# A change to a kernel

A Trainium2 kernel in Tile. Each change is traced through the code before it is run; then its result is given, and at the end why.

## The inputs

From the reference program:

~~~python
D_MODEL = 1024
BATCH = 1
SEQ = 256
DEPTH = 2
GRID_W = 64
CTX_LEN = 256
N_MOD = 9
D_FF = 2816
NA_HEADS = 8
NA_HEAD_DIM = 64
NA_WIDTH = NA_HEADS * NA_HEAD_DIM
NA_KH = 8
NA_KW = 16
POOL_WINDOWS = (2, 4, 8, 16)
POOL_GROUPS = len(POOL_WINDOWS)
POOL_WIDTH = D_MODEL - NA_WIDTH
POOL_GROUP_DIM = POOL_WIDTH // POOL_GROUPS
EVEN_IN_WIDTH = 3 * NA_WIDTH + POOL_WIDTH
EVEN_MIX_WIDTH = NA_WIDTH + POOL_WIDTH
CONV_WIDTH = D_MODEL
CONV_K = 3
N_EVEN = (DEPTH + 1) // 2
N_ODD = DEPTH // 2
RMS_EPS = 1e-6
NEG_INF = -1e30
kernel_name = "hybrid_natten_pool_shortconv_dit"
_drawn_inputs = setup_inputs
def setup_inputs(seed: int = 0) -> dict:
    key = jax.random.key(seed)
    ks = jax.random.split(key, 18)
    D = D_MODEL
    def nrm(k, shape, s):
        return jax.random.normal(k, shape, jnp.float32) * s
    return {
        "x": nrm(ks[0], (BATCH, SEQ, D), 1.0),
        "c": nrm(ks[1], (BATCH, D), 1.0),
        "ctx": nrm(ks[2], (BATCH, CTX_LEN, D), 1.0),
        "c_ctx": nrm(ks[3], (D,), 1.0),
        "mod_w": nrm(ks[4], (DEPTH, D, N_MOD * D), 0.5 * D ** -0.5),
        "mod_b": nrm(ks[5], (DEPTH, N_MOD * D), 0.01),
        "norm_g": 1.0 + nrm(ks[6], (DEPTH, 3, D), 0.02),
        "ffn_w13": nrm(ks[7], (DEPTH, 2, D, 2 * D_FF), D ** -0.5),
        "ffn_w2": nrm(ks[8], (DEPTH, 2, D_FF, D), D_FF ** -0.5),
        "even_w_in": nrm(ks[9], (N_EVEN, D, EVEN_IN_WIDTH), D ** -0.5),
        "even_w_out": nrm(ks[10], (N_EVEN, EVEN_MIX_WIDTH, D), EVEN_MIX_WIDTH ** -0.5),
        "na_rpb": nrm(ks[11], (N_EVEN, NA_HEADS, 2 * NA_KH - 1, 2 * NA_KW - 1), 0.1),
        "pool_w": nrm(ks[12], (N_EVEN, POOL_GROUPS, POOL_GROUP_DIM, POOL_GROUP_DIM), POOL_GROUP_DIM ** -0.5),
        "pool_scale": 1.0 + nrm(ks[13], (N_EVEN, POOL_WIDTH), 0.1),
        "conv_w_in": nrm(ks[14], (N_ODD, D, 3 * CONV_WIDTH), D ** -0.5),
        "conv_w": nrm(ks[15], (N_ODD, CONV_K, CONV_WIDTH), CONV_K ** -0.5),
        "conv_w_out": nrm(ks[16], (N_ODD, CONV_WIDTH, D), CONV_WIDTH ** -0.5),
        "final_g": 1.0 + nrm(ks[17], (D,), 0.02),
    }
def setup_inputs(seed=0):
    import zlib
    import numpy as np
    out = dict(_drawn_inputs(seed))
    spreads = {}
    factors = {'mod_b': 3.06, 'norm_g': 3.816, 'na_rpb': 8.0, 'final_g': 2.892}
    for name, (base, spread) in spreads.items():
        noise = np.random.default_rng([zlib.crc32(name.encode()), seed]).standard_normal(out[name].shape)
        drawn = base * np.exp(spread * noise) if base else spread * noise
        out[name] = jnp.asarray(drawn.astype(out[name].dtype))
    for name, factor in factors.items():
        out[name] = (out[name] * factor).astype(out[name].dtype)
    return out
~~~

## The kernel

This version passes the check below. Parts that the changes do not touch are left out, as marked.

~~~python
from collections import deque
from contextlib import ExitStack
import concourse.bass as bass
import concourse.tile as tile
from concourse import mybir
from concourse._compat import with_exitstack
from concourse.masks import make_identity
F32 = mybir.dt.float32
F32R = mybir.dt.float32r
BF16 = mybir.dt.bfloat16
I32 = mybir.dt.int32
AF = mybir.ActivationFunctionType
ALU = mybir.AluOpType
AX = mybir.AxisListType
P = 128
MANUAL = {mybir.EngineType.Activation, mybir.EngineType.DVE, mybir.EngineType.PE, mybir.EngineType.SP}
D = 1024
KD = D // P
T = 256
TC = 256
DFF = 2816
NF = DFF // P
HALF = NF // 2
NATIVE = 6
NH = 8
DH = 64
GW = 64
KW = 16
RPB_R = 15
RPB_C = 31
WINDOWS = (2, 4, 8, 16)
EPS = 1e-6
NEG = -1e30
URGENT = 400
RATE_FIRST = (3.3, 1.5)
RATE_FFN = (0.66, 0.7)
RATE_CONV = 0.6
CH = 8
OPERAND = 4160
C_MODB = 0
C_G = 144
C_FG = 192
C_PS = 200
C_CW = 204
C_C = 228
NCOL = 244
def out_order(n, late):
    early = [(d, k) for d in range(n) for k in range(KD) if k != late] + [(d, late) for d in range(n)]
    return early + [(d, k) for d in range(n, KD) for k in range(KD)]
EVEN_OUT = (4, 3)
ODD_OUT = (3, 7)
class Stream:
    def __init__(self, nc, raw_pool, split_pool, wst, load_ahead, split_ahead):
        self.nc, self.wst, self.total = nc, wst, 2 * wst.shape[0]
        self.raw_pool, self.split_pool = raw_pool, split_pool
        self.la, self.sa = load_ahead, split_ahead
        self.loaded = self.done = self.used = 0
        self.raw, self.parts = {}, {}
        self.blk = 0
    def raw_tile(self, i):
        self.raw[i] = self.raw_pool.tile([P, 2, D], F32, tag="raw", name=f"raw{i}")
        return self.raw[i]
    def part_tiles(self, c):
        self.parts[c] = tuple(
            self.split_pool.tile([P, CH, P], F32R, tag=t, name=f"{t}{c}") for t in ("whi", "wlo")
        )
        return self.parts[c]
    def load(self):
        while self.loaded * 2 < min(self.total, self.done + self.la):
            i = self.loaded
            self.nc.sync.dma_start(self.raw_tile(i), self.wst[i])
            self.loaded += 1
# ... lines 73 to 85 left out
    def at_chunk(self):
        return self.blk % CH == 0
    def block(self):
        if self.at_chunk():
            self.run = self.get()
        j = self.blk % CH
        self.blk += 1
        return self.run[0][:, j, :], self.run[1][:, j, :]
@with_exitstack
def hybrid_trunk_kernel(ctx: ExitStack, tc: tile.TileContext, xc, cols_d, modw, wst, poolw_d,
                        rpb, notok_d, rcnt_d, out):
    nc = tc.nc
    lead = ctx.enter_context(tc.tile_pool(name="lead", bufs=1))
    nc.vector.memset(lead.tile([P, 32], F32, name="lead"), 0.0)
    wp_raw = ctx.enter_context(tc.tile_pool(name="wraw", bufs=3))
    wp_s = ctx.enter_context(tc.tile_pool(name="wsplit", bufs=4))
    mp = ctx.enter_context(tc.tile_pool(name="mod", bufs=2))
    cp = ctx.enter_context(tc.tile_pool(name="const", bufs=1))
    xp = ctx.enter_context(tc.tile_pool(name="stream", bufs=1))
    tp = ctx.enter_context(tc.tile_pool(name="tmp", bufs=2))
    ps2 = ctx.enter_context(tc.tile_pool(name="ps2", bufs=3, space=bass.MemoryType.PSUM))
    ps1 = ctx.enter_context(tc.tile_pool(name="ps1", bufs=2, space=bass.MemoryType.PSUM))
    def pair(name):
        return ps2.tile([P, 2, 512], F32, tag="pair", name=name)
    def single(name):
        return ps1.tile([P, 512], F32, tag="single", name=name)
    W = Stream(nc, wp_raw, wp_s, wst, 6, 3)
    cols = cp.tile([P, NCOL], F32, name="cols")
    nc.sync.dma_start(cols, cols_d)
    ident = cp.tile([P, P], F32, name="ident")
    make_identity(nc, ident)
    ones = cp.tile([P, 1], F32, name="ones")
    nc.vector.memset(ones, 1.0)
    eps_t = cp.tile([P, 1], F32, name="eps")
    nc.vector.memset(eps_t, EPS)
    warm = cp.tile([P, 4], F32, name="warm")
    nc.vector.memset(warm, 1.0)
    rs2 = cp.tile([P, 2, 258], F32, name="rs2")
    nc.vector.memset(rs2[:, :, 256:258], 1.0)
    xl_all = xp.tile([P, KD, T], F32, name="xl_all")
    xl_t = [xl_all[:, d, :] for d in range(KD)]
    def root_next():
        tc.keep_in_program_order(nc.scalar.activation(warm[:, 1:2], warm[:, 0:1], AF.Sqrt))
    cvec = cp.tile([P, 2, D], F32, name="cvec")
    sc = cp.tile([P, 16], F32, name="sc")
    def spread_c():
        nc.scalar.activation(sc, cols[:, C_C : C_C + 16], AF.Silu)
        root_next()
        for r in range(4):
            pt = single(f"pcv{r}")
            for j in range(4):
                nc.tensor.transpose(
                    pt[:, j * P : j * P + P], sc[:, 4 * r + j : 4 * r + j + 1].to_broadcast([P, P]), ident
                )
            o = cvec[:, r // 2, r % 2 * 512 : r % 2 * 512 + 512]
            if r < 2:
                nc.vector.tensor_copy(o, pt)
            else:
                nc.scalar.copy(o, pt)
    mcol = {}
    gcol = {}
    for l in range(2):
        for s in range(3):
            mcol[l, s, 0] = cp.tile([P, 24], F32, name=f"m{l}{s}")
            gcol[l, s, 0] = cp.tile([P, KD], F32, name=f"g{l}{s}")
    for s in range(2):
        mcol[0, s, 1] = cp.tile([P, 24], F32, name=f"mc0{s}")
        gcol[0, s, 1] = cp.tile([P, KD], F32, name=f"gc0{s}")
    def mod_load(l, s, i):
        raw = mp.tile([P, 2, D], F32, tag="modraw", name=f"mr{l}{s}{i}")
        nc.sync.dma_start(raw, modw[l, s * 12 + i])
        return raw
    def mod_half(l, s, i, q, h, raw):
        j = (i, 8 + i)[h] if i < 8 else 16 + 2 * (i - 8) + h
        m = mcol[l, s, q]
        junk = mp.tile([P, D], BF16, tag="junk", name=f"jk{l}{s}{i}{q}{h}", bufs=1)
        b = C_MODB + 72 * l + 24 * s + j
        nc.vector.tensor_tensor_reduce(
            out=junk, in0=raw[:, h, :], in1=cvec[:, q, :], scale=1.0,
            scalar=cols[:, b : b + 1], op0=ALU.mult, op1=ALU.add,
            accum_out=m[:, j : j + 1],
        )
        if h == 1 and i < 8:
            g0 = C_G + 24 * l + 8 * s + i
            nc.vector.scalar_tensor_tensor(
                gcol[l, s, q][:, i : i + 1], m[:, 8 + i : 9 + i], 1.0,
                cols[:, g0 : g0 + 1], ALU.add, ALU.mult,
            )
        elif i >= 8 and s != 1:
            nc.vector.tensor_scalar_mul(m[:, j : j + 1], m[:, j : j + 1], 0.5)
    def mod_cols(l, s, i, q, raw):
        for h in range(2):
            mod_half(l, s, i, q, h, raw)
# ... lines 179 to 182 left out
    def mod_next():
        l, s, i, conds = todo.popleft()
        raw = mod_load(l, s, i)
        with tc.issue_after(W.last):
            for q in conds:
                mod_cols(l, s, i, q, raw)
    def mod_credit(columns):
        have[0] += columns
        while todo and have[0] >= 2 * len(todo[0][3]):
            have[0] -= 2 * len(todo[0][3])
            mod_next()
    def need_mods(l, s, lo, hi):
        while any(t[:2] == (l, s) and lo <= t[2] < hi for t in todo):
            mod_next()
    neg = cp.tile([P, 1, 1], F32, name="neg")
    nc.gpsimd.memset(neg, NEG)
    roots = [cp.tile([P, 5], F32, name=f"root{i}") for i in range(2)]
    def mm3(out, w, x, first, last):
        (wh, wl), (xh, xl) = w, x
        nc.tensor.matmul(out, wh, xh, start=first, stop=False)
        nc.tensor.matmul(out, wh, xl, start=False, stop=False)
        nc.tensor.matmul(out, wl, xh, start=False, stop=last)
    class Rstd:
        def __init__(self, sums, n, name, after, q=0):
            self.n, self.name, self.after, self.q = n, name, after, q
            self.pt = single(f"pn{name}")
            for b in range(n // P):
                for i, a in enumerate(sums):
                    nc.tensor.matmul(
                        self.pt[:, b : b + 1], a[:, b * P : b * P + P], ones,
                        start=i == 0, stop=i == len(sums) - 1,
                    )
        def root(self):
            with tc.high_priority(offset=URGENT):
                nb = self.n // P
                self.r = r = roots[self.q]
                nc.scalar.activation(r[:, 0:nb], self.pt[:, 0:nb], AF.Sqrt, bias=eps_t[:, 0:1], scale=1.0 / D)
                nc.vector.reciprocal(r[:, 0:nb], r[:, 0:nb])
            return self
        def rows(self):
            n = self.n
            for b in range(n // P):
                nc.tensor.transpose(
                    self.pt[:, b * P : b * P + P], self.r[:, b : b + 1].to_broadcast([P, P]), ident
                )
            return self.pt[:, 0:n].rearrange("p (a b) -> p a b", b=T)
        def spread(self):
            with tc.high_priority(offset=URGENT):
                nc.scalar.copy(rs2[:, self.q : self.q + self.n // T, 0:256], self.rows())
                if self.after is not None:
                    nc.scalar.activation(self.r[:, 4:5], self.r[:, 0:1], self.after)
    class Act:
        def __init__(self, l, s, xs):
            need_mods(l, s, 0, 8)
            self.l, self.s, self.xs, self.name = l, s, xs, f"{l}{s}"
            self.hi, self.lo = (
                xp.tile([P, OPERAND], F32R, tag=t, name=f"{t}{l}{s}")[:, 0 : KD * 516].rearrange(
                    "p (k q t) -> p k q t", k=KD, q=2)
                for t in ("ah", "al")
            )
            self.acc = tp.tile([P, 2, T], F32, tag="acc", name=f"acc{l}{s}", bufs=1)
            for q in range(len(xs)):
                sh = mcol[l, s, q][:, 0:8].unsqueeze(2).to_broadcast([P, KD, 2])
                h = self.hi[:, :, q, 256:258]
                nc.scalar.copy(h, sh)
                nc.vector.tensor_tensor(self.lo[:, :, q, 256:258], sh, h.bitcast(F32), ALU.subtract)
        def feed(self, d, q=0):
            with tc.high_priority(offset=URGENT):
                x = self.xs[q][d]
                g = gcol[self.l, self.s, q][:, d : d + 1]
                h = self.hi[:, d, q, 0:256]
                acc = self.acc[:, q, :]
                sq = acc if d == 0 else tp.tile(
                    [P, T], F32, tag=f"sq{q}", name=f"sq{self.name}{q}{d}", bufs=2 - q
                )
                nc.scalar.activation(h, x, AF.Copy, scale=g)
                nc.vector.scalar_tensor_tensor(
                    self.lo[:, d, q, 0:256], x, g, h.bitcast(F32), ALU.mult, ALU.subtract
                )
                nc.scalar.activation(sq, x, AF.Square)
                if d:
                    nc.vector.tensor_tensor(acc, acc, sq, ALU.add)
        def rstd(self, after):
            n = 256 * len(self.xs)
            return Rstd([self.acc.rearrange("p a b -> p (a b)")[:, 0:n]], n, self.name, after)
        def x(self, k, q):
            return self.hi[:, k, q, :], self.lo[:, k, q, :]
    class Final:
        def __init__(self):
            self.acc = tp.tile([P, 2, T], F32, tag="acc", name="accf", bufs=1)
            self.xg = xp.tile([P, KD, T], F32, tag="ah", name="xg")
        def feed(self, d):
            x, acc = xl_t[d], self.acc[:, 0, :]
            sq = acc if d == 0 else tp.tile([P, T], F32, tag="sq0", name=f"sqf{d}")
            nc.scalar.activation(sq, x, AF.Square)
            nc.scalar.activation(self.xg[:, d, :], x, AF.Copy, scale=cols[:, C_FG + d : C_FG + d + 1])
            if d == KD - 1:
                self.sums = [acc, sq]
            elif d:
                nc.vector.tensor_tensor(acc, acc, sq, ALU.add)
    def proj(pt, q, w, act, streams, ks):
        for st in streams:
            for k in ks:
                mm3(pt[:, q + st, 0:258], (w[0][:, k, :], w[1][:, k, :]), act.x(k, st), k == 0, k == KD - 1)
    def ffn_first():
        with tc.tile_pool(name="g0", bufs=1) as gp:
            xc_all = gp.tile([P, KD, T], F32, name="xc_all")
            xc_t = [xc_all[:, d, :] for d in range(KD)]
            gh = [gp.tile([P, 512], F32R, name=f"gh{f}") for f in range(HALF)]
            gl = [gp.tile([P, 512], F32R, name=f"gl{f}") for f in range(HALF)]
            xh, xl = (
                xp.tile([P, OPERAND], F32R, tag=t, name=n)[:, 0 : KD * 512].rearrange("p (k t) -> p k t", k=KD)
# ... lines 295 to 297 left out
            def mod_load_half(k, h):
                if h == 0:
                    raws[k] = mp.tile([P, 2, D], F32, tag="modraw", name=f"mr00{k}")
                nc.sync.dma_start(raws[k][:, h, :], modw[0, k, :, h, :])
            def load_chunk(k):
                if k % 2 == 0:
                    W.raw_tile(k // 2)
                nc.sync.dma_start(W.raw[k // 2][:, k % 2, :], wst[k // 2, :, k % 2, :])
            def squares(q, xs_all, eng):
                ts = []
                for h in range(2):
                    t = wp_s.tile([P, 4, T], F32, tag=("whi", "wlo")[h], name=f"sq4{q}{h}")
# ... lines 310 to 320 left out
            def unit(k, q):
                if q == 0:
                    xn[k] = gp.tile([P, 2, T], F32, tag="xn", name=f"xn{k}", bufs=3)
                x = (xl_t, xc_t)[q][k]
                nc.vector.tensor_tensor(xn[k][:, q, :], x, rs2[:, q, 0:256], ALU.mult)
            def modulated(k):
                for q in range(2):
                    g, sh = gcol[0, 0, q][:, k : k + 1], mcol[0, 0, q][:, k : k + 1]
                    h = xh[:, k, q * 256 : q * 256 + 256]
                    nc.scalar.activation(h, xn[k][:, q, :], AF.Identity, bias=sh, scale=g)
                for q in range(2):
                    g, sh = gcol[0, 0, q][:, k : k + 1], mcol[0, 0, q][:, k : k + 1]
                    nc.scalar.activation(xn[k][:, q, :], xn[k][:, q, :], AF.Identity, bias=sh, scale=g)
            def low_part(k):
                nc.vector.tensor_tensor(
                    xl[:, k, 0:512], xn[k].rearrange("p a b -> p (a b)"),
                    xh[:, k, 0:512].bitcast(F32), ALU.subtract,
                )
            def split_hi(k):
                src = W.raw[k // 2][:, k % 2, NATIVE * P :]
                hi = W.part_tiles(k)[0]
                nc.scalar.copy(hi.rearrange("p a b -> p (a b)")[:, NATIVE * P :], src)
            def split_lo(k):
                src = W.raw[k // 2][:, k % 2, NATIVE * P :]
                hf, lf = (t.rearrange("p a b -> p (a b)")[:, NATIVE * P :] for t in W.parts[k])
                nc.vector.tensor_tensor(lf, src, hf.bitcast(F32), ALU.subtract)
            def finish(f, pt):
                i = f % HALF
                s = gp.tile([P, 512], F32, tag="s", name=f"s{f}", bufs=2)
                nc.scalar.activation(s, pt[0], AF.Silu)
                nc.vector.tensor_tensor(s, s, pt[1], ALU.mult)
                nc.scalar.copy(gh[i], s)
                nc.vector.tensor_tensor(gl[i], s, gh[i].bitcast(F32), ALU.subtract)
            def xk(k):
                return xh[:, k, 0:512], xl[:, k, 0:512]
            with tc.manual_schedule(engines=MANUAL):
# ... lines 357 to 387 left out
                for k in range(KD):
                    first, last = k == 0, k == KD - 1
                    if k + 2 < KD:
                        for h in range(2):
                            mod_load_half(k + 2, h)
                        load_chunk(k + 2)
                    if not last:
                        for q in range(2):
                            unit(k + 1, q)
# ... lines 397 to 402 left out
                        if k + 2 < KD:
                            mod_cols(0, 0, k + 2, 1, raws[k + 2])
                    wh, wl = W.parts.pop(k)
                    wf = W.raw[k // 2][:, k % 2, :]
                    f32 = xn[k].rearrange("p a b -> p (a b)")
                    for j in range(NATIVE):
                        nc.tensor.matmul(pts[j], wf[:, j * P : j * P + P], f32, start=first, stop=last)
                    for j in range(NATIVE, 8):
                        mm3(pts[j], (wh[:, j, :], wl[:, j, :]), xk(k), first, last)
            W.loaded, W.done, W.used = KD // 2, KD, KD
            W.load()
            for j in range(4):
                finish(j, pts[2 * j : 2 * j + 2])
            nxt = None
            for half in range(2):
                for f in range(4 if half == 0 else HALF, HALF if half == 0 else NF):
                    pa = pair(f"pa{f}")
                    pt = [pa[:, 0, :], pa[:, 1, :]]
                    for ab in range(2):
                        wh, wl = W.get()
                        for k in range(KD):
                            mm3(pt[ab], (wh[:, k, :], wl[:, k, :]), xk(k), k == 0, k == KD - 1)
                    finish(f, pt)
                    mod_credit(RATE_FIRST[0])
                if half == 0:
                    need_mods(0, 0, 8, 12)
                else:
                    root_next()
                    nxt = Act(0, 1, (xl_t, xc_t))
                for d in range(KD):
                    pt = single(f"py{half}{d}")
                    for i in range(HALF):
                        if W.at_chunk():
                            mod_credit(RATE_FIRST[1])
                        mm3(pt, W.block(), (gh[i], gl[i]), i == 0, i == HALF - 1)
                    for q, xs in ((0, xl_t), (1, xc_t)):
                        nc.vector.scalar_tensor_tensor(
                            xs[d], pt[:, q * 256 : q * 256 + 256], mcol[0, 0, q][:, 16 + d : 17 + d], xs[d],
                            ALU.mult, ALU.add,
                        )
                        if half == 1:
                            nxt.feed(d, q)
            return nxt
    def residual(pt, d, l, s):
        with tc.high_priority(offset=URGENT):
            nc.vector.scalar_tensor_tensor(
                xl_t[d], pt[:, 0:256], mcol[l, s, 0][:, 16 + d : 17 + d], xl_t[d], ALU.mult, ALU.add,
            )
    def scaled(pt, rs, n, pool, name):
        t = pool.tile([P, 544], F32, tag="t", name=f"t{name}", bufs=2)[:, 0:516].rearrange("p (a b) -> p a b", a=2)
        if n:
            nc.vector.tensor_tensor(t[:, 0:n, :], pt[:, 0:n, 0:258], rs, ALU.mult)
        else:
            nc.vector.tensor_tensor(t[:, 0, :], pt[:, 0:258], rs, ALU.mult)
        return t
    def lat2(rs):
        return rs[:, 0:1, :].to_broadcast([P, 2, 258])
    def even_mixer(act):
        with tc.tile_pool(name="mix", bufs=2) as ap_:
            mh = ap_.tile([P, KD, T], F32R, name="mh", bufs=1)
            ml = ap_.tile([P, KD, T], F32R, name="ml", bufs=1)
            u = ap_.tile([P, 4, T + 16], F32, tag="th", name="u")
            nc.gpsimd.memset(u, 0.0)
            notok = ap_.tile([P, 1, GW], I32, name="notok", bufs=1)
            nc.sync.dma_start(notok[:, 0, :], notok_d)
            rc = ap_.tile([P, 4, T], F32, tag="tl", name="rc")
            nc.sync.dma_start(rc, rcnt_d.partition_broadcast(P))
            pw = ap_.tile([P, 4, P], F32, tag="sm", name="pw", bufs=4)
            nc.sync.dma_start(pw, poolw_d)
            pwh = ap_.tile([P, 4, P], F32R, name="pwh", bufs=1)
            pwl = ap_.tile([P, 4, P], F32R, name="pwl", bufs=1)
            def pw_split():
                nc.scalar.copy(pwh, pw)
                nc.vector.tensor_tensor(pwl, pw, pwh.bitcast(F32), ALU.subtract)
            def load_bias(i):
                b = ap_.tile([P, 2, 2, 4, GW], F32, tag="bias", name=f"bias{i}")
                for r in range(4):
                    for h in range(2):
                        src = bass.AP(
                            rpb.tensor,
                            rpb.offset + (2 * i + h) * RPB_R * RPB_C + (7 - r) * RPB_C - 48,
                            [[1, GW], [RPB_C, 4], [1, GW]],
                        )
                        nc.sync.dma_start(b[(r % 2) * GW : (r % 2) * GW + GW, r // 2, h], src)
                return b
            def bias_mask(b):
                bf = b.rearrange("p a h k w -> p (a h k) w")
                nc.vector.copy_predicated(
                    bf, notok.to_broadcast([P, 16, GW]), neg.to_broadcast([P, 16, GW])
                )
            u_pairs = []
            def project_u(j):
                pt = pair(f"pu{j}")
                for h in range(2):
                    proj(pt, h, W.get(), act, (0,), range(KD))
                u_pairs.append(pt)
            def u_finish(j):
                t = scaled(u_pairs[j], lat2(rs2), 2, ap_, f"u{j}")
                for h in range(2):
                    nc.vector.tensor_scalar_add(
                        u[:, 2 * j + h, 8 : 8 + T], t[:, h, 0:256], t[:, h, 256:257]
                    )
            def pool_means():
                def add(o, a, b):
                    nc.gpsimd.tensor_tensor(o, a, b, ALU.add)
                s2 = ap_.tile([P, 4, T + 16], F32, tag="th", name="s2")
                s4 = ap_.tile([P, 2, T + 16], F32, name="s4", bufs=1)
                pd = ap_.tile([P, 4, T], F32, tag="tl", name="pd")
                add(pd[:, 0], u[:, 0, 7 : 7 + T], u[:, 0, 8 : 8 + T])
                add(s2[:, 1:4, 0:271], u[:, 1:4, 0:271], u[:, 1:4, 1:272])
                add(pd[:, 1], s2[:, 1, 6 : 6 + T], s2[:, 1, 8 : 8 + T])
                add(s4[:, :, 0:268], s2[:, 2:4, 0:268], s2[:, 2:4, 2:270])
                add(pd[:, 2], s4[:, 0, 4 : 4 + T], s4[:, 0, 8 : 8 + T])
                add(s2[:, 0, 0:264], s4[:, 1, 0:264], s4[:, 1, 4:268])
                add(pd[:, 3], s2[:, 0, 0:T], s2[:, 0, 8 : 8 + T])
                nc.gpsimd.tensor_tensor(pd, pd, rc, ALU.mult)
                nc.gpsimd.tensor_tensor(pd, pd, u[:, :, 8 : 8 + T], ALU.subtract)
                return pd
            pdh, pdl = mh[:, 4:8, :], ml[:, 4:8, :]
            def pool_split(pd):
                nc.scalar.copy(pdh, pd)
                nc.vector.tensor_tensor(pdl, pd, pdh.bitcast(F32), ALU.subtract)
            def pool_map():
                pts = [single(f"pp{g2}") for g2 in range(2)]
                for g in range(4):
                    mm3(pts[g // 2][:, g % 2 * 256 : g % 2 * 256 + 256], (pwh[:, g, :], pwl[:, g, :]),
                        (pdh[:, g, :], pdl[:, g, :]), True, True)
                for g in range(4):
                    src = pts[g // 2][:, g % 2 * 256 : g % 2 * 256 + 256]
                    pcol = cols[:, C_PS + g : C_PS + g + 1]
                    nc.scalar.activation(mh[:, 4 + g, :], src, AF.Copy, scale=pcol)
                    nc.vector.scalar_tensor_tensor(
                        ml[:, 4 + g, :], src, pcol, mh[:, 4 + g, :].bitcast(F32), ALU.mult, ALU.subtract,
                    )
            qs, ks_, vs, held = {}, {}, {}, {}
            def put(name, i, t, n):
                h = ap_.tile([P, n * T], F32R, tag=f"{name}h", name=f"{name}h{i}")
                l = ap_.tile([P, n * T], F32R, tag=f"{name}l", name=f"{name}l{i}")
                for q in range(n):
                    c = slice(q * T, q * T + T)
                    nc.scalar.activation(h[:, c], t[:, q, 0:256], AF.Identity, bias=t[:, q, 256:257])
                for q in range(n):
                    c = slice(q * T, q * T + T)
                    nc.vector.scalar_tensor_tensor(
                        l[:, c], t[:, q, 0:256], t[:, q, 256:257], h[:, c].bitcast(F32), ALU.add, ALU.subtract
                    )
                return h, l
            def q_finish(i):
                with tc.high_priority(offset=URGENT):
                    t = scaled(held["q", i], rs2[:, 0, :], 0, ap_, f"q{i}")
                    qs[i] = put("q", i, t, 1)
            def k_finish(i):
                with tc.high_priority(offset=URGENT):
                    t = scaled(held["k", i], rs2, 2, ap_, f"k{i}")
                    ks_[i] = put("k", i, t, 2)
            def v_finish(i):
                with tc.high_priority(offset=URGENT):
                    vs[i] = t = ap_.tile([P, 544], F32, tag="t", name=f"tv{i}", bufs=2)[:, 0:516].rearrange(
                        "p (a b) -> p a b", a=2)
                    for q in range(2):
                        nc.vector.tensor_tensor(t[:, q, :], held["v", i][q], rs2[:, q, :], ALU.mult)
                    for q in range(2):
                        nc.vector.tensor_scalar_add(t[:, q, 0:256], t[:, q, 0:256], t[:, q, 256:257])
            def proj1(pt, w, ks):
                for k in ks:
                    mm3(pt[:, 0:258], (w[0][:, k, :], w[1][:, k, :]), act.x(k, 0), k == 0, k == KD - 1)
            def v_turn(i):
                vt = vs[i]
                pt = single(f"pvt{i}")
                for c in range(4):
                    nc.tensor.transpose(pt[:, c * P : c * P + P], vt[:, c // 2, c % 2 * P : c % 2 * P + P], ident)
                vh = ap_.tile([P, 512], F32R, tag="vh", name=f"vh{i}", bufs=1)
                vl = ap_.tile([P, 512], F32R, tag="vl", name=f"vl{i}", bufs=1)
                nc.scalar.copy(vh, pt)
                nc.vector.tensor_tensor(vl, pt, vh.bitcast(F32), ALU.subtract)
                return vh, vl
            def scores(i, b):
                (qh, ql), (kh_, kl_) = qs[i], ks_[i]
                sms, sts, pts = {}, {}, []
                for h in range(2):
                    pt = pair(f"ps{i}{h}")
                    pts.append(pt)
                    r = slice(h * DH, h * DH + DH)
                    for qt in range(2):
                        c = slice(qt * P, qt * P + P)
                        mm3(pt[:, qt, :], (qh[r, c], ql[r, c]), (kh_[r, :], kl_[r, :]), True, True)
                        sm = ap_.tile([P, 512], F32, tag="sm", name=f"sm{i}{h}{qt}", bufs=4)
                        st = ap_.tile([P, 3], F32, tag="st", name=f"st{i}{h}{qt}", bufs=4)
                        sms[h, qt], sts[h, qt] = sm, st
                def top(h, pt):
                    for qt in range(2):
                        nc.scalar.activation(sms[h, qt][:, 256:512], pt[:, qt, 256:512], AF.Copy, scale=DH**-0.5)
                    for qt in range(2):
                        nc.vector.scalar_tensor_tensor(
                            sms[h, qt][:, 0:256].rearrange("p (k w) -> p k w", w=GW),
                            pt[:, qt, 0:256].rearrange("p (k w) -> p k w", w=GW), DH**-0.5,
                            b[:, qt, h, :, ::-1], ALU.mult, ALU.add,
                        )
                        nc.vector.tensor_reduce(sts[h, qt][:, 0:1], sms[h, qt], AX.X, ALU.max, negate=True)
                def power(h):
                    for qt in range(2):
                        sm, st = sms[h, qt], sts[h, qt]
                        nc.scalar.activation(sm, sm, AF.Exp, bias=st[:, 0:1], accum_out=st[:, 1:2])
                def weights(h):
                    for qt in range(2):
                        st, sm = sts[h, qt], sms[h, qt]
                        nc.vector.reciprocal(st[:, 2:3], st[:, 1:2])
                        nc.vector.tensor_scalar_mul(sm, sm, st[:, 2:3])
                return [[sms[h, 0], sms[h, 1]] for h in range(2)], lambda h: top(h, pts[h]), power, weights
            def turn(i, h, probs):
                th = ap_.tile([P, 4 * T + 64], F32R, tag="th", name=f"th{i}{h}")[:, 0 : 4 * T].rearrange(
                    "p (c t) -> p c t", c=4)
                tl = ap_.tile([P, 4, T], F32R, tag="tl", name=f"tl{i}{h}")
                pt = pair(f"pT{i}{h}")
                for qt in range(2):
                    for c in range(4):
                        nc.tensor.transpose(pt[:, qt, c * P : c * P + P], probs[qt][:, c * P : c * P + P], ident)
                return th, tl, pt
            def turn_finish(th, tl, pt):
                for qt in range(2):
                    src = pt[:, qt, :].rearrange("p (c t) -> p c t", t=P)
                    o = slice(qt * P, qt * P + P)
                    nc.scalar.copy(th[:, :, o], src)
                    nc.vector.tensor_tensor(tl[:, :, o], src, th[:, :, o].bitcast(F32), ALU.subtract)
            def weigh(i, turned, v):
                vh, vl = v
                pt = pair(f"po{i}")
                for h in range(2):
                    th, tl, _ = turned[h]
                    for c in range(4):
                        s = slice(c * P, c * P + P)
                        mm3(pt[:, h, 0:256], (vh[:, s], vl[:, s]), (th[:, c, :], tl[:, c, :]), c == 0, c == 3)
                return pt
            def weigh_finish(i, pt):
                for h in range(2):
                    r = slice(h * DH, h * DH + DH)
                    nc.scalar.copy(mh[r, i, :], pt[r, h, 0:256])
                    nc.vector.tensor_tensor(ml[r, i, :], pt[r, h, 0:256], mh[r, i, :].bitcast(F32), ALU.subtract)
            wq, wk = W.get(), W.get()
            held["q", 0], held["k", 0] = single("pq0"), pair("pk0")
            for ks in (range(KD - 1), range(KD - 1, KD)):
# ... lines 644 to 660 left out
            u_finish(1)
            pd = pool_means()
            bias_mask(bias[0])
            def proj_v(i, w):
                held["v", i] = []
                for q in range(2):
                    pt = single(f"pv{i}{q}")[:, 0:258]
                    for k in range(KD):
                        mm3(pt, (w[0][:, k, :], w[1][:, k, :]), act.x(k, q), k == 0, k == KD - 1)
                    held["v", i].append(pt)
            for i in range(4):
# ... lines 672 to 675 left out
                if i + 1 < 4:
# ... lines 677 to 691 left out
                    for t in tn:
                        turn_finish(*t)
                    k_finish(i + 1)
                    proj_v(i + 1, wv)
                    po = weigh(i, tn, v)
                    v_finish(i + 1)
                    weigh_finish(i, po)
                    bias_mask(bias[i + 1])
                    if i == 0:
                        pool_split(pd)
                    if i == 1:
                        pool_map()
                else:
                    a2 = Act(0, 2, (xl_t,))
                    need_mods(0, 1, 8, 12)
                    proj_out = OutProj(mh, ml, 0, a2, EVEN_OUT)
                    top(0)
                    top(1)
                    power(0)
                    power(1)
                    root_next()
                    weights(0)
                    weights(1)
                    proj_out.early(0)
                    proj_out.early(1)
                    tn = [turn(i, h, pr[h]) for h in range(2)]
                    for t in tn:
                        turn_finish(*t)
                    proj_out.early(2)
                    proj_out.early(3)
                    po = weigh(i, tn, v)
                    weigh_finish(i, po)
                    proj_out.rest()
            return a2
    class OutProj:
        def __init__(self, xh, xl, l, nxt, order):
            self.x, self.l, self.nxt, (self.n, self.late) = (xh, xl), l, nxt, order
            self.order = out_order(*order)
            self.pts = {}
        def block(self, d, k, first, last):
            assert (d, k) == self.order.pop(0)
            xh, xl = self.x
            mm3(self.pts[d][:, 0:256], W.block(), (xh[:, k, :], xl[:, k, :]), first, last)
        def early(self, d):
            if d < 2:
                self.pts[d] = single(f"pwo{self.l}{d}")
            else:
                if d == 2:
                    self.both = pair(f"pwo{self.l}2")
                self.pts[d] = self.both[:, d - 2, :]
            for k in range(KD):
                if k != self.late:
                    self.block(d, k, k == 0, False)
        def rest(self):
            for d in range(self.n):
                self.block(d, self.late, False, True)
                self.done(d)
            for d in range(self.n, KD):
                self.pts[d] = single(f"pwo{self.l}{d}")
                for k in range(KD):
                    self.block(d, k, k == 0, k == KD - 1)
                self.done(d)
        def done(self, d):
            residual(self.pts[d], d, self.l, 1)
            self.nxt.feed(d)
    def ffn(act, l, s, gp, nxt_of, rate1, rate2):
        gh = [gp.tile([P, T], F32R, tag=f"gh{f}", name=f"gh{l}{s}_{f}") for f in range(NF)]
        gl = [gp.tile([P, T], F32R, tag=f"gl{f}", name=f"gl{l}{s}_{f}") for f in range(NF)]
        def finish(f, pt):
            t = scaled(pt, lat2(rs2), 2, gp, f"f{l}{s}{f}")
            sl = gp.tile([P, T], F32, tag="sl", bufs=2, name=f"sl{l}{s}{f}")
            nc.scalar.activation(sl, t[:, 0, 0:256], AF.Silu, bias=t[:, 0, 256:257])
            nc.vector.scalar_tensor_tensor(sl, t[:, 1, 0:256], t[:, 1, 256:257], sl, ALU.add, ALU.mult)
            nc.scalar.copy(gh[f], sl)
            nc.vector.tensor_tensor(gl[f], sl, gh[f].bitcast(F32), ALU.subtract)
        for f in range(NF):
            pt = pair(f"pf{l}{s}{f}")
            if f == 0:
                ws = W.get(), W.get()
                for ks in (range(KD - 1), range(KD - 1, KD)):
                    for h in range(2):
                        proj(pt, h, ws[h], act, (0,), ks)
                rr = act.rstd(AF.Silu)
                held = pt
                continue
            for h in range(2):
                w = W.get()
                if f == 1 and h == 0:
                    rr.root()
                proj(pt, h, w, act, (0,), range(KD))
            if f == 1:
                rr.spread()
                finish(0, held)
            finish(f, pt)
            mod_credit(rate1)
        root_next()
        need_mods(l, s, 8, 12)
        nxt = nxt_of()
        for d in range(KD):
            pt = single(f"pz{l}{s}{d}")
            for f in range(NF):
                if W.at_chunk():
                    mod_credit(rate2)
                mm3(pt[:, 0:256], W.block(), (gh[f], gl[f]), f == 0, f == NF - 1)
            residual(pt, d, l, s)
            nxt.feed(d)
        return nxt
    def odd_mixer(act, gp, rate):
        yh = gp.tile([P, KD, T], F32R, name="yh")
        yl = gp.tile([P, KD, T], F32R, name="yl")
        zs = []
        for b in range(2):
            z = gp.tile([P, T + 32], F32, name=f"zpad{b}")[:, 0 : T + 2]
            nc.gpsimd.memset(z, 0.0)
            zs.append(z)
        def finish(j, pt, pb):
            cw = [cols[:, C_CW + 8 * n + j : C_CW + 8 * n + j + 1] for n in range(3)]
            z = zs[j % 2]
            xi = gp.tile([P, T], F32, tag="sl", bufs=2, name=f"xi{j}")
            y = gp.tile([P, T], F32, tag="y", bufs=2, name=f"y{j}")
            t = scaled(pt, lat2(rs2), 2, gp, f"c{j}")
            nc.scalar.activation(xi, t[:, 0, 0:256], AF.Identity, bias=t[:, 0, 256:257])
            nc.vector.scalar_tensor_tensor(
                z[:, 1 : T + 1], t[:, 1, 0:256], t[:, 1, 256:257], xi, ALU.add, ALU.mult
            )
            nc.vector.tensor_scalar_mul(y, z[:, 0:T], cw[0])
            for n in (1, 2):
                nc.vector.scalar_tensor_tensor(y, z[:, n : n + T], cw[n], y, ALU.mult, ALU.add)
            t = scaled(pb, rs2[:, 0, :], 0, gp, f"b{j}")
            nc.vector.scalar_tensor_tensor(y, t[:, 0, 0:256], t[:, 0, 256:257], y, ALU.add, ALU.mult)
            nc.scalar.copy(yh[:, j, :], y)
            nc.vector.tensor_tensor(yl[:, j, :], y, yh[:, j, :].bitcast(F32), ALU.subtract)
        for j in range(KD):
            pt, pb = pair(f"pc{j}"), single(f"pb{j}")
            if j == 0:
                ws = W.get(), W.get()
                for ks in (range(KD - 1), range(KD - 1, KD)):
                    for h in range(2):
                        proj(pt, h, ws[h], act, (0,), ks)
                rr = act.rstd(AF.Silu)
            else:
                for h in range(2):
                    proj(pt, h, W.get(), act, (0,), range(KD))
            w = W.get()
            if j == 0:
                rr.root()
            for k in range(KD):
                mm3(pb[:, 0:258], (w[0][:, k, :], w[1][:, k, :]), act.x(k, 0), k == 0, k == KD - 1)
            if j == 0:
                rr.spread()
            finish(j, pt, pb)
            mod_credit(rate)
        root_next()
        need_mods(1, 1, 8, 12)
        a2 = Act(1, 2, (xl_t,))
        proj_out = OutProj(yh, yl, 1, a2, ODD_OUT)
        for d in range(3):
            proj_out.early(d)
        proj_out.rest()
        return a2
    act = ffn_first()
    act = even_mixer(act)
    with tc.tile_pool(name="g1", bufs=1) as gp:
        act = ffn(act, 0, 2, gp, lambda: Act(1, 0, (xl_t,)), *RATE_FFN)
        act = ffn(act, 1, 0, gp, lambda: Act(1, 1, (xl_t,)), *RATE_FFN)
        act = odd_mixer(act, gp, RATE_CONV)
        fin = ffn(act, 1, 2, gp, Final, *RATE_FFN)
        rs = Rstd(fin.sums, 256, "f", None).root().rows()
        done = xp.tile([P, KD, T], F32, tag="al", name="done")
        for a, b in ((0, 1), (1, 2), (2, 4), (4, 6), (6, 8)):
            o = done[:, a:b, :]
            nc.vector.tensor_tensor(o, fin.xg[:, a:b, :], rs.to_broadcast([P, b - a, T]), ALU.mult)
            nc.sync.dma_start(out[:, a:b, :], o)
def _blocks(w, cols):
    import numpy as np
    v = w.reshape(KD, P, w.shape[1])
    return [np.ascontiguousarray(v[:, :, c : c + P].transpose(1, 0, 2)).reshape(P, D) for c in cols]
def _pack(inp):
# ... lines 870 to 872 left out
    def w2_chunks(w2, fs):
        v = w2.reshape(NF, P, KD, P)[fs]
        b = v.transpose(2, 0, 1, 3).reshape(-1, P, P)
        for c in range(0, len(b), CH):
            chunks.append(np.ascontiguousarray(b[c : c + CH].transpose(1, 0, 2)).reshape(P, D))
    def out_chunks(w, order):
        b = [w[P * k : P * k + P, P * d : P * d + P] for d, k in out_order(*order)]
        for c in range(0, len(b), CH):
            chunks.append(np.concatenate(b[c : c + CH], axis=1))
    def ab(fs):
        r = []
        for i in fs:
            r += [i * P, DFF + i * P]
        return r
# ... lines 887 to 891 left out
    w2_chunks(w2[0, 0], slice(0, HALF))
    chunks += _blocks(w13[0, 0], ab(range(HALF, NF)))
    w2_chunks(w2[0, 0], slice(HALF, NF))
    win = f["even_w_in"][0]
    for i in range(4):
        chunks += _blocks(win, [P * i, 512 + P * i, 1024 + P * i])
        if i == 0:
            chunks += _blocks(win, [1536 + P * j for j in range(4)])
    out_chunks(f["even_w_out"][0], EVEN_OUT)
    def ffn(l, s):
        chunks.extend(_blocks(w13[l, s], ab(range(NF))))
        w2_chunks(w2[l, s], slice(0, NF))
    ffn(0, 1)
    ffn(1, 0)
    cw = f["conv_w_in"][0]
    for j in range(KD):
        chunks.extend(_blocks(cw, [2048 + P * j, 1024 + P * j, P * j]))
    out_chunks(f["conv_w_out"][0], ODD_OUT)
    ffn(1, 1)
    assert len(chunks) % 2 == 0
    wst = np.stack([np.stack(chunks[i : i + 2], axis=1) for i in range(0, len(chunks), 2)])
    mt = f["mod_w"].transpose(0, 2, 1).reshape(2, 3, 24, P, D)
    order = []
# ... lines 915 to 935 left out
    notok = np.tile((~ok).astype(np.int32), (2, 1))
# ... lines 937 to 954 left out
def kernel(**inputs):
# ... lines 956 to 963 left out
    for name, a in packed.items():
        arrays[f"in_{name}"] = a
        args.append(nc.dram_tensor(f"in_{name}", a.shape, _mybir.dt.from_np(a.dtype), kind="ExternalInput").ap())
    o = nc.dram_tensor("out_0", (P, KD, T), F32, kind="ExternalOutput").ap()
# ... lines 968 to 973 left out
~~~

## The check

Each version is built for the chip and then run in the instruction-level simulator with its race detector on. The run must end, and the outputs must be finite and agree with the reference within bounds. A version can fail by a data race, a semaphore race, a deadlock, NaN or inf, wrong values, a read of memory that it has not written, or a refusal by the build. The simulator fills memory that was never written with NaN and refuses most reads of bytes that still belong to an earlier tile. Tile gives a tile its slot at its first write; tiles of one tag take their slots in the order in which the code first writes them, while other ready work may be reordered; a deadlock over slots is found when the kernel is built.

## Change 1, to the kernel above

~~~diff
--- before.py
+++ after.py
@@ -202,6 +202,13 @@
         nc.tensor.matmul(out, wh, xh, start=first, stop=False)
         nc.tensor.matmul(out, wh, xl, start=False, stop=False)
         nc.tensor.matmul(out, wl, xh, start=False, stop=last)
+    def mm2(out, w, x, first, last):
+        (wh, wl), both = w, x.rearrange("p a b -> p (a b)")
+        if not last:
+            nc.tensor.matmul(out, wh, both, start=first, stop=False)
+        nc.tensor.matmul(out[:, 0:256], wl, x[:, 0, :], start=False, stop=False)
+        if last:
+            nc.tensor.matmul(out, wh, both, start=False, stop=True)
     class Rstd:
         def __init__(self, sums, n, name, after, q=0):
             self.n, self.name, self.after, self.q = n, name, after, q
@@ -445,9 +452,11 @@
             return nxt
     def residual(pt, d, l, s):
         with tc.high_priority(offset=URGENT):
-            nc.vector.scalar_tensor_tensor(
-                xl_t[d], pt[:, 0:256], mcol[l, s, 0][:, 16 + d : 17 + d], xl_t[d], ALU.mult, ALU.add,
-            )
+            for h in range(2):
+                nc.vector.scalar_tensor_tensor(
+                    xl_t[d], pt[:, h * 256 : h * 256 + 256], mcol[l, s, 0][:, 16 + d : 17 + d], xl_t[d],
+                    ALU.mult, ALU.add,
+                )
     def scaled(pt, rs, n, pool, name):
         t = pool.tile([P, 544], F32, tag="t", name=f"t{name}", bufs=2)[:, 0:516].rearrange("p (a b) -> p a b", a=2)
         if n:
@@ -459,8 +468,8 @@
         return rs[:, 0:1, :].to_broadcast([P, 2, 258])
     def even_mixer(act):
         with tc.tile_pool(name="mix", bufs=2) as ap_:
-            mh = ap_.tile([P, KD, T], F32R, name="mh", bufs=1)
-            ml = ap_.tile([P, KD, T], F32R, name="ml", bufs=1)
+            m2 = ap_.tile([P, KD, 2, T], F32R, name="m2", bufs=1)
+            mh, ml = m2[:, :, 0, :], m2[:, :, 1, :]
             u = ap_.tile([P, 4, T + 16], F32, tag="th", name="u")
             nc.gpsimd.memset(u, 0.0)
             notok = ap_.tile([P, 1, GW], I32, name="notok", bufs=1)
@@ -704,7 +713,7 @@
                 else:
                     a2 = Act(0, 2, (xl_t,))
                     need_mods(0, 1, 8, 12)
-                    proj_out = OutProj(mh, ml, 0, a2, EVEN_OUT)
+                    proj_out = OutProj(m2, 0, a2, EVEN_OUT)
                     top(0)
                     top(1)
                     power(0)
@@ -724,14 +733,13 @@
                     proj_out.rest()
             return a2
     class OutProj:
-        def __init__(self, xh, xl, l, nxt, order):
-            self.x, self.l, self.nxt, (self.n, self.late) = (xh, xl), l, nxt, order
+        def __init__(self, x, l, nxt, order):
+            self.x, self.l, self.nxt, (self.n, self.late) = x, l, nxt, order
             self.order = out_order(*order)
             self.pts = {}
         def block(self, d, k, first, last):
             assert (d, k) == self.order.pop(0)
-            xh, xl = self.x
-            mm3(self.pts[d][:, 0:256], W.block(), (xh[:, k, :], xl[:, k, :]), first, last)
+            mm2(self.pts[d], W.block(), self.x[:, k], first, last)
         def early(self, d):
             if d < 2:
                 self.pts[d] = single(f"pwo{self.l}{d}")
@@ -755,15 +763,14 @@
             residual(self.pts[d], d, self.l, 1)
             self.nxt.feed(d)
     def ffn(act, l, s, gp, nxt_of, rate1, rate2):
-        gh = [gp.tile([P, T], F32R, tag=f"gh{f}", name=f"gh{l}{s}_{f}") for f in range(NF)]
-        gl = [gp.tile([P, T], F32R, tag=f"gl{f}", name=f"gl{l}{s}_{f}") for f in range(NF)]
+        g2 = [gp.tile([P, 2, T], F32R, tag=f"g{f}", name=f"g{l}{s}_{f}") for f in range(NF)]
         def finish(f, pt):
             t = scaled(pt, lat2(rs2), 2, gp, f"f{l}{s}{f}")
             sl = gp.tile([P, T], F32, tag="sl", bufs=2, name=f"sl{l}{s}{f}")
             nc.scalar.activation(sl, t[:, 0, 0:256], AF.Silu, bias=t[:, 0, 256:257])
             nc.vector.scalar_tensor_tensor(sl, t[:, 1, 0:256], t[:, 1, 256:257], sl, ALU.add, ALU.mult)
-            nc.scalar.copy(gh[f], sl)
-            nc.vector.tensor_tensor(gl[f], sl, gh[f].bitcast(F32), ALU.subtract)
+            nc.scalar.copy(g2[f][:, 0, :], sl)
+            nc.vector.tensor_tensor(g2[f][:, 1, :], sl, g2[f][:, 0, :].bitcast(F32), ALU.subtract)
         for f in range(NF):
             pt = pair(f"pf{l}{s}{f}")
             if f == 0:
@@ -792,13 +799,12 @@
             for f in range(NF):
                 if W.at_chunk():
                     mod_credit(rate2)
-                mm3(pt[:, 0:256], W.block(), (gh[f], gl[f]), f == 0, f == NF - 1)
+                mm2(pt, W.block(), g2[f], f == 0, f == NF - 1)
             residual(pt, d, l, s)
             nxt.feed(d)
         return nxt
     def odd_mixer(act, gp, rate):
-        yh = gp.tile([P, KD, T], F32R, name="yh")
-        yl = gp.tile([P, KD, T], F32R, name="yl")
+        y2 = gp.tile([P, KD, 2, T], F32R, name="y2")
         zs = []
         for b in range(2):
             z = gp.tile([P, T + 32], F32, name=f"zpad{b}")[:, 0 : T + 2]
@@ -819,8 +825,8 @@
                 nc.vector.scalar_tensor_tensor(y, z[:, n : n + T], cw[n], y, ALU.mult, ALU.add)
             t = scaled(pb, rs2[:, 0, :], 0, gp, f"b{j}")
             nc.vector.scalar_tensor_tensor(y, t[:, 0, 0:256], t[:, 0, 256:257], y, ALU.add, ALU.mult)
-            nc.scalar.copy(yh[:, j, :], y)
-            nc.vector.tensor_tensor(yl[:, j, :], y, yh[:, j, :].bitcast(F32), ALU.subtract)
+            nc.scalar.copy(y2[:, j, 0, :], y)
+            nc.vector.tensor_tensor(y2[:, j, 1, :], y, y2[:, j, 0, :].bitcast(F32), ALU.subtract)
         for j in range(KD):
             pt, pb = pair(f"pc{j}"), single(f"pb{j}")
             if j == 0:
@@ -844,7 +850,7 @@
         root_next()
         need_mods(1, 1, 8, 12)
         a2 = Act(1, 2, (xl_t,))
-        proj_out = OutProj(yh, yl, 1, a2, ODD_OUT)
+        proj_out = OutProj(y2, 1, a2, ODD_OUT)
         for d in range(3):
             proj_out.early(d)
         proj_out.rest()
~~~

### Trace

1. Hunks in order.
 - `mm2`: new helper; a 512-column `wh` product over hi and lo together, a 256-column `wl` product into columns 0:256; reversed when `last`.
 - `residual`: two VectorE accumulations into `xl_t[d]`, from PSUM columns 0:256 and 256:512.
 - `even_mixer`: `m2 [P, KD, 2, T]` replaces `mh` and `ml`, which become views.
 - Call `OutProj(m2, 0, a2, EVEN_OUT)`.
 - `OutProj`: stores one `x`; `block` calls `mm2` on the full 512-column `self.pts[d]`.
 - `ffn`: `g2[f] [P, 2, T]`, tags `g0`..`g21`, replaces `gh`/`gl`; `finish` and the second matmul loop follow.
 - `odd_mixer`: `y2 [P, KD, 2, T]` replaces `yh`/`yl`; call updated.

2. Arithmetic of `mm2`. Columns 0:256 receive wh·xh + wl·xh; columns 256:512 receive wh·xl. `mm3` formed wh·xh + wh·xl + wl·xh in one place. The new `residual` computes xl = pt[:, 0:256]·g + xl, then xl = pt[:, 256:512]·g + xl, which is g times the same three terms. Only rounding order differs. The same column `mcol[l, s, 0][:, 16 + d : 17 + d]` is used for both.

3. Are there callers of `residual` whose tile has no upper half? Printed callers are `OutProj.done` and the second loop of `ffn`, both fed by `mm2`. `ffn_first` has its own `scalar_tensor_tensor` on `py` tiles and still uses `mm3` with its own `gh`, `gl`. Those are 512-wide because they hold two streams, and are untouched.

4. Accumulation flags in `ffn`, NF = 22. f = 0: `both` with start=True over 512 columns, then `wl` into 0:256 with start=False. The first clears the bank's bits and sets them for all 512 columns while overwriting; the second adds. f = 11: both add. f = 21: `last` skips the first branch, `wl` adds into 0:256, then `both` adds over 512 with stop=True. Each of 22 indices contributes exactly two matmuls. A call with first and last both true would start with an accumulating `wl`; NF = 22 and KD = 8 exclude it.

5. Flags in `OutProj`. EVEN_OUT = (4, 3): `early(d)` runs k = 0,1,2,4,5,6,7, starting at k == 0, never last; `rest` gives k = 3 with first False, last True. ODD_OUT = (3, 7): early k = 0..6, then 7. For d = 4..7 (even) or 3..7 (odd), k = 0 starts and k = 7 is last. The assertion on `out_order` sees the same sequence, so weight blocks still match.

6. Can a start clear another open group? `single` is [P, 512] fp32 = 2048 bytes, one bank. For d = 2 and 3, `self.both[:, d - 2, :]` gives two separate 2048-byte banks of the pair. With the output now 512 wide, d = 2 ends exactly where bank 1 begins. The zero region is the bank times the quadrants written, so d = 3's start leaves d = 2's bits alone. Four open groups occupy four banks. The Trainium skill's PSUM page caps one matmul at 512 fp32 columns, and this one is exactly 512.

7. Operand forms. `self.x[:, k]` of a 4-D tile gives [P, 2, 256]; flattened it has 512 contiguous F32R elements, since k steps 512 and the inner pair steps 256. `g2[f]` is a 3-D tile; `xn[k].rearrange("p a b -> p (a b)")` is the same operation on a tile of that shape. A moving operand of 512 F32R columns appears already in `xk(k)`; the skill's limit is 128×512. Stationary operands are still the [P, 128] slices of `W.block()`. Both matmul operands are F32R and PSUM is fp32.

8. Is every byte of `both` written before it is read? `g2[f]`: half 0 by `nc.scalar.copy`, half 1 by the VectorE subtract, each f through `finish(f, pt)`, f = 0 via `held`. All 22 are traced before the second loop. `y2`: j = 0..7 both halves in `finish(j, pt, pb)`, ahead of `OutProj`. `m2`: k = 4..7 by `pool_map` (called at i == 1), both halves; k = 0..3 by `weigh_finish(i, po)`, with r = 0:64 and 64:128 covering all partitions. k = 3 is written at i = 3 before `proj_out.rest()`, and `early` skips it. The i = 0..2 writes come in earlier trips.

9. Do the strided views `mh`, `ml` misaddress? `m2[:, :, 0, :]` has strides 512 and 1. `pdh = mh[:, 4:8, :]` steps 512 across 4, inner 256; a same-size bitcast changes nothing. `pdh[:, g, :]` is contiguous for `mm3`. The partition dimension remains dim 0. `pool_map` reads slices 4..7 by matmul and overwrites slice 4+g afterwards: all four `mm3` calls precede the writes in code, and Tile orders the write after the read. Lines 644-660 and 677-691 are left out; any use of `mh` or `ml` there still finds the names.

10. Could interleaving hi and lo in one tile create false dependencies that cycle? If a tracker treated `mh` and `ml` ranges as overlapping, edges would still run from earlier to later code, such as `early` reads before `weigh_finish(3)` writes. That only delays. `early(2)`, `early(3)` need nothing from `weigh_finish(3)`, and `rest` comes after it. No backward edge arises.

11. Slots. PSUM tile requests are unchanged: two singles and one pair for the early outputs, pairs for `turn` and `weigh`. `residual` holds pt for one more VectorE read, released before later singles need it, with no wait on a later tile. `g{f}` with bufs=1 is reused across three `ffn` calls: the new tile's first write waits for the old call's last `mm2`, whose inputs never need the new one.

12. Space: `m2` is 8·2·256·4 = 16384 bytes against 2·8192; `y2` likewise; `g2` is 22·2048 = 45056 against 44·1024. No growth.

13. Names. `y2` (default tag) shares a name with `name=f"y{j}"` at j = 2, in the same pool. Does that merge the slots? The latter has explicit `tag="y"`, so the tags differ: the default tag is `y2`. Repeated tile names already occur in `s{f}` at f = 2, 4 against `s2`, `s4` of `pool_means`, though in separate pools. The printed lines give no key that depends on the bare name within a pool; a small doubt stays. Tags `g0`..`g21` meet no other tag of that pool.

14. Neighbours on VectorE in `residual`: the second instruction reads the `xl_t[d]` written by the first. The skill warns that the DRAIN does not make this safe without a semaphore; Tile tracks the access and inserts the wait, as for the `acc` chain. `nxt.feed(d)` comes after both in code, so its ScalarE reads depend on the second write. Each instruction has only one PSUM tensor input. VectorE reads the bank only after the stopping matmul, which covers all 512 columns.

15. Weighing. Arithmetic, flags, bank bounds, coverage of writes and space all close. The riskiest new access is the read of PSUM columns 256:512 in `residual`, closed by `nc.tensor.matmul(out, wh, both, start=first, stop=False)` writing them from the first block on. The remaining risk is the shared name `y2`. The forecast is a pass.

Verdict before the run: it passes the check (chance of passing: 90 in 100).

### Result

The version passed the check. It also gave the right result on a Trainium2 chip.

## Why change 1 passed

A near version was refused by the build:

~~~text
AssertionError: Matmult output 0 (po0_3374): the access pattern [[1024, 128], [0, 2], [1, 256]] ([step, count] pairs, steps in elements) names some elements more than once. No semaphore wait can go between two writes of one instruction, and bass does not define which of them stays (an accumulating DMA loses additions). Name each element once, or split the instruction into several, each waiting for the one before to complete.
  line 854, in hybrid_trunk_kernel: act = even_mixer(act)
  line 699, in even_mixer: po = weigh(i, tn, v)
  line 637, in weigh: mm2(pt[:, h, 0:256], (vh[:, s], vl[:, s]), t2[:, c], c == 0, c == 3)
[cut]
~~~

From that version to this one (the hunks that bear on the fault; 7 others are left out):

~~~diff
--- before.py
+++ after.py
@@ -204,7 +204,10 @@
         nc.tensor.matmul(out, wl, xh, start=False, stop=last)
     def mm2(out, w, x, first, last):
-        wh, wl = w
-        nc.tensor.matmul(out, wl, x[:, 0, :], start=first, stop=False)
-        nc.tensor.matmul(out.unsqueeze(1).to_broadcast([P, 2, x.shape[2]]), wh, x, start=False, stop=last)
+        (wh, wl), both = w, x.rearrange("p a b -> p (a b)")
+        if not last:
+            nc.tensor.matmul(out, wh, both, start=first, stop=False)
+        nc.tensor.matmul(out[:, 0:256], wl, x[:, 0, :], start=False, stop=False)
+        if last:
+            nc.tensor.matmul(out, wh, both, start=False, stop=True)
     class Rstd:
         def __init__(self, sums, n, name, after, q=0):
@@ -450,7 +453,9 @@
     def residual(pt, d, l, s):
         with tc.high_priority(offset=URGENT):
-            nc.vector.scalar_tensor_tensor(
-                xl_t[d], pt[:, 0:256], mcol[l, s, 0][:, 16 + d : 17 + d], xl_t[d], ALU.mult, ALU.add,
-            )
+            for h in range(2):
+                nc.vector.scalar_tensor_tensor(
+                    xl_t[d], pt[:, h * 256 : h * 256 + 256], mcol[l, s, 0][:, 16 + d : 17 + d], xl_t[d],
+                    ALU.mult, ALU.add,
+                )
     def scaled(pt, rs, n, pool, name):
         t = pool.tile([P, 544], F32, tag="t", name=f"t{name}", bufs=2)[:, 0:516].rearrange("p (a b) -> p a b", a=2)
@@ -632,8 +638,8 @@
                 pt = pair(f"po{i}")
                 for h in range(2):
-                    t2 = turned[h][0]
+                    th, tl, _ = turned[h]
                     for c in range(4):
                         s = slice(c * P, c * P + P)
-                        mm2(pt[:, h, 0:256], (vh[:, s], vl[:, s]), t2[:, c], c == 0, c == 3)
+                        mm3(pt[:, h, 0:256], (vh[:, s], vl[:, s]), (th[:, c, :], tl[:, c, :]), c == 0, c == 3)
                 return pt
             def weigh_finish(i, pt):
@@ -734,5 +740,5 @@
         def block(self, d, k, first, last):
             assert (d, k) == self.order.pop(0)
-            mm2(self.pts[d][:, 0:256], W.block(), self.x[:, k], first, last)
+            mm2(self.pts[d], W.block(), self.x[:, k], first, last)
         def early(self, d):
             if d < 2:
@@ -794,5 +800,5 @@
                 if W.at_chunk():
                     mod_credit(rate2)
-                mm2(pt[:, 0:256], W.block(), g[f], f == 0, f == NF - 1)
+                mm2(pt, W.block(), g2[f], f == 0, f == NF - 1)
             residual(pt, d, l, s)
             nxt.feed(d)
~~~

The risky place is the second half of each accumulator. `mm2` must add wh·xh, wh·xl and wl·xh, yet hi and lo are now streamed together in one matmul against the stationary wh.

The near version did this by folding both halves onto the same 256 outputs: `out.unsqueeze(1).to_broadcast([P, 2, x.shape[2]])`. The message prints that output as `[[1024, 128], [0, 2], [1, 256]]`. The step of 0 with count 2 names each element twice, and the build refused it at `weigh`. The rule comes from the message: one instruction's output may name each element once. The PSUM skill page describes accumulation by matmuls.

Here `nc.tensor.matmul(out, wh, both, ...)` writes 512 distinct columns, exactly one 2 KiB bank. `OutProj.block` and `ffn` pass the full-width tile. `residual` then adds columns 0:256 and 256:512, each times the same column, so all three terms reach `xl_t[d]`.

The first product has `start=first` over all 512 columns and precedes the `wl` product, which adds to 0:256. The d = 2 and d = 3 groups lie in separate banks of `self.both`, so neither start clears the other's bits. `weigh` went back to `mm3`: its `weigh_finish` reads only `pt[r, h, 0:256]`.

The trace in hindsight. The forecast was right. Steps 2, 4 and 6 decided it: the algebra, the start over 512 columns, and one bank per group. The counts recompute: 16384 bytes for `m2`, 45056 for `g2`, 22 indices of two matmuls each. Step 9 touches left-out lines (644 to 660 and 677 to 691) and says so. The result settles step 13's doubt: the name `y2` shared with `y{j}` at j = 2 does no harm. Step 7 checked the flattened moving operand but did not ask whether the output names each element once, the question the near version failed; here the output is a plain 512-column tile, so it closes.

To carry over. When one matmul is made to stream hi and lo halves together, check that its output names every element once, fits one PSUM bank, and that every consumer adds both halves.
